# A change to a kernel

A Trainium2 kernel in raw Bass. Each change is traced through the code before it is run; then its result is given, and at the end why.

## The inputs

From the reference program:

~~~python
D_MODEL = 1024
BATCH = 1
SEQ = 512
DEPTH = 2
N_BRANCH = 4
BRANCH_WIDTH = 512
CONV_TAPS = 3
SC_WIDTH = BRANCH_WIDTH
NSA_HEADS = 8
NSA_KV_GROUPS = 2
NSA_HPG = NSA_HEADS // NSA_KV_GROUPS
NSA_HEAD_DIM = BRANCH_WIDTH // NSA_HEADS
CMP_BLOCK = 32
CMP_STRIDE = 16
SEL_BLOCK = 64
SEL_TOP_N = 16
SEL_Q_CHUNK = 32
WINDOW = 512
WIN_Q_BLOCK = 128
ROPE_THETA = 500000.0
ROPE_DIM = NSA_HEAD_DIM // 4
FORCE_SCORE = 1.0e4
RET_HEADS = 4
RET_HEAD_DIM = BRANCH_WIDTH // RET_HEADS
RET_CHUNK = 128
RET_THETA = 10000.0
POOL_WINDOWS = (2, 4, 8, 16)
POOL_GROUPS = 4
POOL_GROUP_DIM = BRANCH_WIDTH // POOL_GROUPS
D_FF = 2816
EPS = 1e-6
NEG_INF = -1e30
IN_SPLITS = (3 * SC_WIDTH, NSA_HEADS * NSA_HEAD_DIM, 3 * 2 * NSA_KV_GROUPS * NSA_HEAD_DIM, 3 * NSA_HEADS, 4 * BRANCH_WIDTH, BRANCH_WIDTH, N_BRANCH * D_MODEL)
D_IN = sum(IN_SPLITS)
kernel_name = 'hybrid_gated_parallel_mixer'
_drawn_inputs = setup_inputs
def setup_inputs(seed: int = 0) -> dict:
    key = jax.random.key(seed)
    ks = jax.random.split(key, 21)
    f32 = jnp.float32
    Dh = NSA_HEAD_DIM
    def nrm(k, shape, scale):
        return jax.random.normal(k, shape, f32) * scale
    def gain(k, shape):
        return 1.0 + 0.02 * jax.random.normal(k, shape, f32)
    return {
        'x': nrm(ks[0], (BATCH, SEQ, D_MODEL), 1.0),
        'norm1_g': gain(ks[1], (DEPTH, D_MODEL)),
        'w_in': nrm(ks[2], (DEPTH, D_MODEL, D_IN), D_MODEL ** -0.5),
        'b_gate': nrm(ks[3], (DEPTH, N_BRANCH * D_MODEL), 0.02),
        'sc_conv': nrm(ks[4], (DEPTH, CONV_TAPS, SC_WIDTH), CONV_TAPS ** -0.5),
        'cmp_pe': nrm(ks[5], (DEPTH, CMP_BLOCK, Dh), 0.1),
        'cmp_w1_k': nrm(ks[6], (DEPTH, CMP_BLOCK, Dh, Dh), (CMP_BLOCK * Dh) ** -0.5),
        'cmp_w2_k': nrm(ks[7], (DEPTH, Dh, Dh), Dh ** -0.5),
        'cmp_w1_v': nrm(ks[8], (DEPTH, CMP_BLOCK, Dh, Dh), (CMP_BLOCK * Dh) ** -0.5),
        'cmp_w2_v': nrm(ks[9], (DEPTH, Dh, Dh), Dh ** -0.5),
        'ret_gn_g': gain(ks[10], (DEPTH, BRANCH_WIDTH)),
        'pool_w': nrm(ks[11], (DEPTH, POOL_GROUPS, POOL_GROUP_DIM, POOL_GROUP_DIM), POOL_GROUP_DIM ** -0.5),
        'pool_scale': gain(ks[12], (DEPTH, BRANCH_WIDTH)),
        'w_branch': nrm(ks[13], (DEPTH, N_BRANCH, BRANCH_WIDTH, D_MODEL), BRANCH_WIDTH ** -0.5),
        'w_o': nrm(ks[14], (DEPTH, D_MODEL, D_MODEL), D_MODEL ** -0.5),
        'norm2_g': gain(ks[15], (DEPTH, D_MODEL)),
        'w_up': nrm(ks[16], (DEPTH, D_MODEL, 2 * D_FF), D_MODEL ** -0.5),
        'ffn_conv': nrm(ks[17], (DEPTH, CONV_TAPS, D_FF), CONV_TAPS ** -0.5),
        'w_down': nrm(ks[18], (DEPTH, D_FF, D_MODEL), D_FF ** -0.5),
        'final_norm_g': gain(ks[19], (D_MODEL,)),
    }
def setup_inputs(seed=0):
    import zlib
    import numpy as np
    out = dict(_drawn_inputs(seed))
    spreads = {}
    factors = {'b_gate': 7.152,
     'ret_gn_g': 7.104,
     'pool_scale': 4.795,
     'norm2_g': 2.95,
     'final_norm_g': 8.054,
     'cmp_pe': 5.866,
     'cmp_w1_k': 3.63,
     'cmp_w2_k': 3.745}
    for name, (base, spread) in spreads.items():
        noise = np.random.default_rng([zlib.crc32(name.encode()), seed]).standard_normal(out[name].shape)
        drawn = base * np.exp(spread * noise) if base else spread * noise
        out[name] = jnp.asarray(drawn.astype(out[name].dtype))
    for name, factor in factors.items():
        out[name] = (out[name] * factor).astype(out[name].dtype)
    return out
~~~

## The kernel

This version passes the check below. Parts that the changes do not touch are left out, as marked.

~~~python
import itertools
from contextlib import ExitStack
import numpy as np
import concourse.bass as bass
from concourse import mybir
F32 = mybir.dt.float32
F32R = mybir.dt.float32r
ALU = mybir.AluOpType
ACT = mybir.ActivationFunctionType
AX = mybir.AxisListType
P = 128
S = 512
D = 1024
DC = D // P
LAYERS = 2
BW = 512
BC = BW // P
FF = 2816
FC = FF // P
HEADS, KV_GROUPS, DH = 8, 2, 64
BLOCK, STRIDE = 32, 16
NCMP = (S - BLOCK) // STRIDE + 1
RH, RD = 4, 128
# ... lines 24 to 26 left out
QT = S // P
# ... lines 28 to 36 left out
DG = 3
GROUPS = D0 + DC * DG
assert GROUPS % RING == 0 and J_GROUPS % RING == 0
# ... lines 40 to 66 left out
for _i, _n in enumerate(STEP_SLOT):
# ... lines 68 to 73 left out
    if 1 <= _i <= len(VISITS):
        SIDE[_n].append(("scale", _i - 1))
# ... lines 76 to 124 left out
for _slot in SIDE:
    for _e in _slot:
        if _e[0] in ("scores", "scale"):
# ... lines 128 to 130 left out
        if _e[0] in ("cmp_scores", "cmp_scale", "scale", "ret_end", "ret_state") or _e[0] == "conv" and _e[2] == 1:
# ... lines 132 to 145 left out
VEC, NVEC = _columns([("norm1", DC), ("norm2", DC), ("b_gate", 4 * DC), ("sc_conv", 3 * BC), ("ret_gn", BC),
                      ("pool_scale", BC), ("ffn_conv", 3 * FC), ("pe", BLOCK), ("w2k", DH), ("w2v", DH)])
CON, NCON = _columns([("ident", P), ("swap", P), ("ones", P), ("causal", S), ("cmp_mask", QT * NCMP), ("seen", 1),
                      ("eps", 1), ("cos_a", S), ("sin_a", S), ("cos_c", NCMP), ("sin_c", NCMP), ("cos_r", S),
                      ("sin_r", S), ("pool_fix", 16 * 4)])
def build(nc, xT, weights, vec, w1, pool_w, consts, decay, out):
    with ExitStack() as ctx:
        sem = lambda name: ctx.enter_context(nc.semaphore(name))
        KB = 1024
# ... lines 155 to 160 left out
        xg_hi = at("xg_hi", [P, DC, S], F32R, 16 * KB)
        xg_lo = at("xg_lo", [P, DC, S], F32R, 32 * KB)
# ... lines 163 to 200 left out
        R = W + 32 * KB
# ... lines 202 to 212 left out
        rstd = at("rstd", [P, S], F32, R + 8 * KB)
        ssq = at("ssq", [P, S], F32, R + 10 * KB)
# ... lines 215 to 217 left out
        vc_ = at("vec", [P, NVEC], F32, R3)
# ... lines 219 to 235 left out
        pad_out = small[:, 144:146]
        def C(name, n, rows=P):
            return con[0:rows, CON[name]:CON[name] + n]
        def V(name, i=0, n=1):
            return vc_[:, VEC[name] + i:VEC[name] + i + n]
        ident, swap, ones = C("ident", P), C("swap", P), C("ones", P)
        bank = lambda name: ctx.enter_context(nc.psum_tensor(name, [P, S], F32))
        acc = [bank(f"acc{i}") for i in range(2)]
        s_bank = [bank(f"s{i}") for i in range(2)]
        t_bank = [bank(f"t{i}") for i in range(2)]
# ... lines 246 to 259 left out
        spread_ready = sem("spread_ready")
        vec_ready = sem("vec_ready")
        w2v_ready = sem("w2v_ready")
        w1_ready = [sem("w1k_ready"), sem("w1v_ready")]
        x_in = [sem(f"x_in{c}") for c in range(DC)]
        pool_w_ready = sem("pool_w_ready")
        dec_ready = sem("dec_ready")
        rot_ready = [sem("rot_ready0"), sem("rot_ready1")]
        v_made = sem("v_made")
        a_made = sem("a_made")
        xg_ready = sem("xg_ready")
        ssq_ready = sem("ssq_ready")
        sq_ready = sem("sq_ready")
        root_ready = sem("root_ready")
        inverse_ready = sem("inverse_ready")
        rstd_ready = sem("rstd_ready")
        ssq_zero = sem("ssq_zero")
        tanh_ready = sem("tanh_ready")
        mrg_ready = sem("mrg_ready")
        conv_ready = sem("conv_ready")
        silu_ready = sem("silu_ready")
        act_ready = sem("act_ready")
# ... lines 282 to 287 stand in the diff
            return L * len(S_USES) + S_USES.index(name) + 1
        def t_use(L, name):
            return L * len(T_USES) + T_USES.index(name) + 1
        def v_count(L, name):
            return L * len(V_MADE) + V_MADE.index(name) + 1
        def a_count(L, name):
            return L * len(A_MADE) + A_MADE.index(name) + 1
        def pv_count(L, name):
            return L * len(PV_MADE) + PV_MADE.index(name) + 1
        def s_of(name):
            return s_bank[S_USES.index(name) % 2]
        def t_of(name):
            return t_bank[T_USES.index(name) % 2]
        ROT = {n: i for i, n in enumerate(["k0", "k1", "q0", "q1", "q2", "q3"])}
        for h in range(RH):
            ROT[("rq", h)], ROT[("rk", h)] = 6 + 2 * h, 7 + 2 * h
        ROT_DMA = 16 * (3 * 4 + RH * 2)
        def rot_value(L, name):
            i = ROT[name] // 2
            return L * ROT_DMA + 16 * (4 * (i + 1) if i < 3 else 12 + 2 * (i - 2))
        A_AT = {"k0": 4, "k1": 4, "q0": 6, "q1": 7, "q2": 8, "q3": 9}
        def spread(a, dims):
            return bass.AP(a.tensor, a.offset, [list(a.ap[0]), *dims])
# ... lines 311 to 316 left out
        def _(sp):
            def load_group(g, slot):
                sp.dma_start(w_raw[:, slot, :],
                             weights[bass.ds(g, 1), :, :].rearrange("a p n -> (a p) n")).then_inc(raw_ready[slot], 16)
            def load_groups(L, first, last):
                with sp.Fori(0, (last - first) // RING) as t:
                    for k in range(RING):
                        g = L * GROUPS + t * RING + (first + k)
                        sp.wait_ge(lo_ready, 1 + 2 * (g - (RING - 1)))
                        load_group(g + 0, (first + k) % RING)
            load_group(0, 0)
            sp.dma_start(vc_[:, :], vec[0, :, :]).then_inc(vec_ready, 16)
            for c in range(DC):
                sp.dma_start(x[:, c, :], xT[:, c, :]).then_inc(x_in[c], 16)
            load_group(1, 1)
            squares = CON["causal"]
            sp.dma_start(con[:, 0:squares], consts[:, 0:squares]).then_inc(square_ready, 16)
            load_group(2, 2)
            sp.dma_start(con[:, squares:], consts[:, squares:]).then_inc(con_ready, 16)
            with sp.Fori(0, LAYERS) as L:
                sp.wait_ge(halves, 1 + L * (2 * GROUPS))
                for k in range(RING):
                    g = RING + k
                    sp.wait_ge(lo_ready, 1 + 2 * (L * GROUPS + (g - (RING - 1))))
                    load_group(L * GROUPS + g, g % RING)
                    if k == 2:
                        sp.dma_start(w2v[DH:P, :], vec[bass.ds(L, 1), 0:DH, VEC["w2v"]:VEC["w2v"] + DH].rearrange("a p n -> (a p) n")).then_inc(w2v_ready, 16)
                    if k < 2:
                        sp.dma_start((w1k, w1v)[k][:, :, :],
                                     w1[bass.ds(L * 2 + k, 1), :, :, :].rearrange("a p l n -> (a p) l n")).then_inc(w1_ready[k], 16)
                load_groups(L, 2 * RING, D0 + RING)
                sp.wait_ge(act_ready, 1 + L * FC + FC)
# ... lines 349 to 355 stand in the diff
        def _(pool):
            def low_half(g, slot):
                pool.wait_ge(hi_ready, g)
                for half in range(2):
                    part = slice(half * CH * P // 2, (half + 1) * CH * P // 2)
                    nc.gpsimd.tensor_tensor(w_lo[:, slot, part], w_raw[:, slot, part], w_hi[:, slot, part].bitcast(F32),
                                            ALU.subtract).then_inc(lo_ready, 1)
            pool.wait_ge(lo_ready, 1 + 4)
            low_half(RING, 2)
# ... lines 365 to 370 stand in the diff
                at_g = L * (2 * GROUPS) + 2 * g
                turns = L * (16 * GROUPS // RING) + 16 * ((g + 2) // RING + 1)
                if loop is not None:
                    at_g = at_g + loop * (2 * per)
                    turns = turns + loop * (16 * per // RING)
                slot = (g + 2) % RING
                act.wait_ge(halves, 1 + at_g)
                act.wait_ge(raw_ready[slot], turns)
                nc.scalar.activation(w_hi[:, slot, :], w_raw[:, slot, :], ACT.Copy).then_inc(hi_ready, 1)
            def root(use, L):
                act.wait_ge(s_done, s_use(L, use))
                act.wait_ge(con_ready, 16)
                nc.scalar.activation(root4, s_of(use)[:, 0:QT], ACT.Sqrt, bias=C("eps", 1),
                                     scale=1.0 / D).then_inc(root_ready, 1)
            def root_spread(use, L):
                act.wait_ge(s_done, s_use(L, use))
                nc.scalar.activation(rstd[:, :], s_of(use)[:, :], ACT.Copy).then_inc(rstd_ready, 1)
            def rotate_partners(L, name):
                i = ROT[name]
                dst = rot[:, i % 2, :]
                if isinstance(name, str):
# ... lines 392 to 397 left out
                        act.wait_ge(v_made, v_count(L, before))
                    src = kT[:, int(name[1]), :] if name[0] == "k" else qT[:, int(name[1]), :]
                    for g in range(KV_GROUPS):
                        o = 64 * g
                        act.dma_start(dst[o:o + 8, :], src[o + 8:o + 16, :]).then_inc(rot_ready[i % 2], 16)
                        act.dma_start(dst[o + 8:o + 16, :], src[o:o + 8, :]).then_inc(rot_ready[i % 2], 16)
                else:
                    act.wait_ge(acc_free, 1 + L * TILES + (A_GROUPS + B_TILES.index(name) + 2))
                    before = [n for n, k in ROT.items() if k == i - 2][0]
                    act.wait_ge(v_made, v_count(L, before))
                    src = (rq if name[0] == "rq" else rk)[:, name[1] % 2, :]
                    act.dma_start(dst[0:64, :], src[64:128, :]).then_inc(rot_ready[i % 2], 16)
                    act.dma_start(dst[64:128, :], src[0:64, :]).then_inc(rot_ready[i % 2], 16)
            act.wait_ge(zero_made, 2)
            nc.scalar.activation(pad_out, pad_out, ACT.Sqrt)
            def first_high(g):
                act.wait_ge(raw_ready[g], 16)
                nc.scalar.activation(w_hi[:, g, :], w_raw[:, g, :], ACT.Copy).then_inc(hi_ready, 1)
            first_high(0)
            act.wait_ge(vec_ready, 16)
            for c in range(DC):
                act.wait_ge(x_in[c], 16)
# ... lines 420 to 432 stand in the diff
                        act.wait_ge(acc_free, 1 + L * TILES + g)
                        nc.scalar.activation((k_cmp[:, :], v_cmp[:, :], kT[:, 0, :], kT[:, 1, :])[g - 1], acc[(g - 1) % 2][:, :],
                                             ACT.Copy).then_inc(acc_free, 1)
                    if g == 3:
                        root_spread("spread1", L)
                    for name in ("k0", "k1", "q0", "q1", "q2", "q3"):
                        if A_AT[name] == g - 1:
                            rotate_partners(L, name)
                    if g == 7:
                        act.wait_ge(v_made, v_count(L, "arg"))
                        nc.scalar.activation(hid_a, hid_a, ACT.Tanh, scale=0.7978845608028654).then_inc(a_made, 1)
                    if g == 11:
                        act.wait_ge(acc_free, 1 + L * TILES + 12)
                        nc.scalar.activation(sc[:, 2, :], sc[:, 2, :], ACT.Tanh, scale=0.5).then_inc(a_made, 1)
                for b in range(B_GROUPS):
                    ahead(L, A_GROUPS + b)
                    if 0 < b and B_TILES[b - 1][0] in ("rq", "rk"):
                        rotate_partners(L, B_TILES[b - 1])
                    if b == 0:
                        act.wait_ge(v_made, v_count(L, "win_v"))
                        act.dma_start(rise, bass.AP(decay.tensor, decay.offset, [[0, P], [P * S, RH], [1, P]])).then_inc(dec_ready, 16)
                        act.dma_start(fall, decay.rearrange("h p n -> p h n")[:, :, P - 8:P]).then_inc(dec_ready, 16)
                    if b == 15:
                        act.wait_ge(acc_free, 1 + L * TILES + (A_GROUPS + 15))
                        act.dma_start(sc[:, 3, :].rearrange("p (g n) -> p g n", g=4),
                                      pool_w[bass.ds(L, 1), :, :, :].rearrange("a p g n -> (a p) g n")).then_inc(pool_w_ready, 16)
                    for n in range(4 * b, 4 * b + 4):
                        for e in SIDE[n]:
                            if e[0] == "cmp_scores":
                                act.wait_ge(v_made, v_count(L, e))
                                nc.scalar.activation(cmp_real, cmp_real, ACT.Exp,
                                                     scale=DH ** -0.5).then_inc(a_made, 1)
                            elif e[0] == "scores":
                                qi, _, js = VISITS[e[1]]
                                w = (qi + 1) * P
                                for g in range(KV_GROUPS):
                                    act.wait_ge(s_free, 1 + s_use(L, (*e, g)) + 1)
                                    for i in range(len(js)):
                                        part, c = pr_of(e[1], g)[:, i * w:(i + 1) * w], g * len(js) + i
                                        ins = nc.scalar.activation(part, part, ACT.Exp, bias=nmax[:, c:c + 1], scale=-1.0,
                                                                   accum_out=den[:, c:c + 1])
                                    ins.then_inc(a_made, 1)
                            elif e[0] == "scale":
# ... lines 476 to 478 left out
                                for g in range(KV_GROUPS):
                                    for i in range(len(js)):
                                        part, c = pr_of(e[1], g)[:, i * w:(i + 1) * w], g * len(js) + i
                                        ins = nc.scalar.activation(part, part, ACT.Copy, scale=scl[e[1] % 2][:, c:c + 1])
                                    ins.then_inc(a_made, 1)
                            elif e[0] == "attn_hi":
                                qi = e[1]
                                act.wait_ge(pv_done, pv_count(L, ("values", LAST_VISIT[qi], 1)))
                                nc.scalar.activation(y_hi[1][:, :, qi * P:(qi + 1) * P], o_bank[qi % 2][:, :].rearrange("p (j n) -> p j n", j=BC),
                                                     ACT.Copy).then_inc(a_made, 1)
                            elif e[0] == "ret_turn":
                                act.wait_ge(t_done, t_use(L, e))
                                act.wait_ge(dec_ready, L * 32 + 32)
                                nc.scalar.activation(rv[:, :, :], t_of(e)[:, :].rearrange("p (k n) -> p k n", k=QT), ACT.Copy,
                                                     scale=fall[:, e[1], 7:8]).then_inc(t_free, 1)
                            elif e[0] == "ret_keys":
                                act.wait_ge(t_done, t_use(L, e))
                                nc.scalar.activation(ret_k, t_of(e)[:, 0:3 * P].rearrange("p (c n) -> p c n", c=3), ACT.Copy).then_inc(t_free, 1)
                            elif e[0] == "ret_state":
                                act.wait_ge(s_done, s_use(L, e))
                                nc.scalar.activation(state, s_of(e)[:, 0:3 * P], ACT.Copy, scale=gamma[e[1]] ** P).then_inc(a_made, 1)
                            elif e[0] == "ret_hi":
                                act.wait_ge(v_made, v_count(L, ("ret_end", e[1])))
                                nc.scalar.activation(y_hi[2][:, e[1], :], pT[:, 0, :], ACT.Copy).then_inc(a_made, 1)
                            elif e[0] == "conv" and e[2] == 2:
                                act.wait_ge(v_made, v_count(L, ("conv", e[1], 1)))
                                nc.scalar.activation(y_hi[0][:, e[1], :], sc[:, 2, :], ACT.Copy).then_inc(a_made, 1)
                            elif e[0] == "ret_gate":
                                act.wait_ge(acc_free, 1 + L * TILES + (A_GROUPS + B_TILES.index(("rg", e[1])) + 2))
                                nc.scalar.activation(rg_t[:, :], rg[:, :], ACT.Tanh, scale=0.5).then_inc(a_made, 1)
                            elif e[0] == "ret_values":
                                act.wait_ge(pv_done, pv_count(L, e))
                                nc.scalar.activation(pT[:, 1, :], o_bank[e[1] % 2][:, :], ACT.Square).then_inc(a_made, 1)
                                nc.scalar.activation(pT[:, 0, :], o_bank[e[1] % 2][:, :], ACT.Copy).then_inc(o_free, 1)
                            elif e[0] == "ret_var":
                                act.wait_ge(s_done, s_use(L, e))
                                act.wait_ge(con_ready, 16)
                                nc.scalar.activation(ret_inv, s_of(e)[:, 0:QT], ACT.Sqrt, bias=C("eps", 1),
                                                     scale=1.0 / RD).then_inc(a_made, 1)
                with act.Fori(0, DC) as j:
                    for k in range(J_GROUPS):
                        ahead(L, J0 + k, j, J_GROUPS)
                        if 1 <= k <= 4:
# ... lines 522 to 524 left out
                            nc.scalar.activation(work[:, n, :], work[:, n, :], ACT.Tanh, scale=0.5,
                                                 bias=half_b[:, bass.ds(j + n * DC, 1)]).then_inc(tanh_ready, 1)
                for j in range(DC):
                    ahead(L, O0 + j)
# ... lines 529 to 531 left out
                def up(i, g, loop=None):
                    for k in range(2):
                        if loop is None:
                            ahead(L, g + k)
                        else:
                            ahead(L, g + k, loop, 2 * 3)
                        if i is None and k == 0:
                            act.wait_ge(acc_free, 1 + L * TILES + (TO0 + DC + 1))
                            nc.scalar.activation(work[:, 2 + (DC - 1) % 2, :], x[:, DC - 1, :], ACT.Square).then_inc(sq_ready, 1)
                        if i is None and k == 0:
                            root("sumsq2", L)
                            root_spread("spread2", L)
                        if k == 1:
                            act.wait_ge(conv_ready, L * FC + (1 if i is None else i + 1))
                            nc.scalar.activation(work[:, 2, :], work[:, 1, :], ACT.Tanh, scale=0.5).then_inc(silu_ready, 1)
                up(None, U0)
                with act.Fori(0, (FC - 1) // 3) as t:
                    for k in range(3):
                        up(t * 3 + (k + 1), U0 + 2 + 2 * k, t)
                with act.Fori(0, DC // 2) as t:
                    for k in range(2):
                        for m in range(DG):
                            ahead(L, D0 + DG * k + m, t, 2 * DG)
# ... lines 555 to 564 stand in the diff
            made = {"s": 0, "t": 0, "v": 0}
            class Chain:
                def __init__(self, s):
                    self.s, self.base, self.n = s, 0, 0
                def __call__(self, ins):
                    self.n += 1
                    ins.then_inc(self.s, 1)
                    dve.wait_ge(self.s, self.base + self.n)
                def turn(self, base, n):
                    self.base, self.n, self.per = base, 0, n
                def end(self):
                    assert self.n == self.per, (self.s, self.n)
            then = Chain(chain)
            def split_x(c, gain, x_c, hi, lo):
                then_ = current[0]
                then_(ve.tensor_scalar(hi, x_c, gain, None, ALU.mult))
                ve.scalar_tensor_tensor(out=lo, in0=x_c, scalar=gain, in1=hi.bitcast(F32),
                                        op0=ALU.mult, op1=ALU.subtract).then_inc(xg_ready, 1)
            current = [then]
            for s in (acc_free, s_free, t_free, o_free):
                dve.sem_inc(s, 2)
            for s in (lo_ready, mrg_ready, act_ready):
                dve.sem_inc(s, 1)
            ve.memset(rstd[:, 0:P], 0.0).then_inc(zero_made, 1)
            ve.memset(small[:, :], 0.0).then_inc(zero_made, 1)
            dve.wait_ge(vec_ready, 16)
            def first_low(g):
                dve.wait_ge(hi_ready, g + 1)
                for half in range(2):
                    part = slice(half * CH * P // 2, (half + 1) * CH * P // 2)
                    ve.tensor_tensor(w_lo[:, g, part], w_raw[:, g, part], w_hi[:, g, part].bitcast(F32),
                                     ALU.subtract).then_inc(lo_ready, 1)
            first_low(0)
            for c in range(DC):
                dve.wait_ge(x_hi_ready, c + 1)
                ve.scalar_tensor_tensor(out=xg_lo[:, c, :], in0=x[:, c, :], scalar=V("norm1", c), in1=xg_hi[:, c, :].bitcast(F32),
                                        op0=ALU.mult, op1=ALU.subtract).then_inc(xg_ready, 1)
            first_low(1)
            for c in range(DC):
                dve.wait_ge(sq_ready, c + 1)
                if c == 0:
                    ve.tensor_copy(ssq[:, :], first_sq[:, 0, :]).then_inc(ssq_ready, 1)
                else:
                    dve.wait_ge(ssq_ready, c)
                    ve.tensor_tensor(ssq[:, :], ssq[:, :], first_sq[:, c, :], ALU.add).then_inc(ssq_ready, 1)
            CHAIN0 = then.n
            SSQ0 = DC
            with dve.Fori(0, LAYERS) as L:
                then.turn(CHAIN0 + L * CHAIN_LAYER, CHAIN_LAYER)
                current[0] = then
                def take(T, out, in1=None, op=ALU.mult, count=None):
                    dve.wait_ge(halves, 1 + L * (2 * GROUPS) + 2 * (T + 1))
                    ve.tensor_tensor(out, acc[T % 2][0:out.shape[0], :], rstd[0:out.shape[0], :], op).then_inc(acc_free, 1)
# ... lines 618 to 620 left out
                def s_end(ins, name, wait=False):
                    made["s"] += 1
                    assert S_USES.index(name) + 1 == made["s"], name
# ... lines 624 to 628 left out
                def t_end(ins, name):
                    made["t"] += 1
                    assert T_USES.index(name) + 1 == made["t"], name
                    ins.then_inc(t_free, 1)
                def v_end(ins, name, wait=False):
                    made["v"] += 1
                    assert V_MADE.index(name) + 1 == made["v"], name
# ... lines 636 to 638 left out
                def inverse_root(n):
                    use, spread_ = f"sumsq{n + 1}", f"spread{n + 1}"
# ... lines 641 to 667 left out
                def windows(src, dst, name):
                    view = src.rearrange("p (m h l q) -> p q h m l", h=STRIDE // 4, l=2, q=2)
                    pe_ = V("pe", 0, BLOCK).rearrange("p (a h l q) -> p q a h l", a=2, l=2, q=2)
# ... lines 671 to 693 left out
                dve.wait_ge(vec_ready, L * 16 + 16)
                then(ve.tensor_scalar(half_b, V("b_gate", 0, 4 * DC), 0.5, None, ALU.mult))
# ... lines 696 to 701 left out
                then(ve.tensor_tensor(k_cmp[:, :], k_cmp[:, :], rstd[:, :], ALU.mult))
                windows(k_cmp[:, :], win_k, "win_k")
                then(ve.tensor_tensor(v_cmp[:, :], v_cmp[:, :], rstd[:, :], ALU.mult))
                for i in range(KV_GROUPS):
                    dve.wait_ge(acc_free, 1 + L * TILES + (i + 4))
                    v_end(ve.tensor_tensor(kT[:, i, :], kT[:, i, :], rstd[:, :], ALU.mult), f"k{i}_scaled", wait=True)
# ... lines 708 to 741 left out
                v_end(ve.scalar_tensor_tensor(out=center[:, :], in0=ones, scalar=-1.0 / RD, in1=ident, op0=ALU.mult, op1=ALU.add), "center")
                dve.wait_ge(halves, 1 + L * (2 * GROUPS) + 24)
# ... lines 744 to 755 left out
                def cmp_scores(e):
# ... lines 757 to 762 left out
                    v_end(ve.tensor_tensor(cmp_real, cmp_real, c_max.unsqueeze(2).to_broadcast([P, HEADS, NCMP]),
                                           ALU.subtract), e)
# ... lines 765 to 785 left out
                def scale(e):
# ... lines 787 to 802 left out
                def attn_lo(e):
                    qi = e[1]
                    src = o_bank[qi % 2][:, :].rearrange("p (j n) -> p j n", j=BC)
                    hi, lo = (y[1][:, :, qi * P:(qi + 1) * P] for y in (y_hi, y_lo))
                    dve.wait_ge(a_made, a_count(L, ("attn_hi", qi)))
                    ve.tensor_tensor(lo, src, hi.bitcast(F32), ALU.subtract).then_inc(o_free, 1)
# ... lines 809 to 813 left out
                def ret_mask(e):
                    then(ve.tensor_scalar(mask, C("causal", S)[:, S - P:S], -1.0, 1.0, ALU.mult, ALU.min))
                    then(ve.tensor_tensor(mask, mask, ident, ALU.add))
# ... lines 817 to 839 left out
                def ret_end(e):
# ... lines 841 to 844 left out
                    s_end(ve.scalar_tensor_tensor(out=o, in0=o, scalar=V("ret_gn", h), in1=s_of(("ret_spread", h))[:, :],
                                                  op0=ALU.mult, op1=ALU.mult), ("ret_spread", h), wait=True)
                    v_end(ve.scalar_tensor_tensor(out=o, in0=o, scalar=0.5, in1=rg[:, :], op0=ALU.mult, op1=ALU.mult), e, wait=True)
                def ret_split(e):
                    dve.wait_ge(a_made, a_count(L, ("ret_hi", e[1])))
                    then(ve.tensor_tensor(y_lo[2][:, e[1], :], pT[:, 0, :], y_hi[2][:, e[1], :].bitcast(F32), ALU.subtract))
                def pool(e):
                    g = e[1]
                    s_wait(e)
                    sc_ = V("pool_scale", g)
                    hi, lo = y_hi[3][:, g, :], y_lo[3][:, g, :]
                    then(ve.tensor_scalar(hi, s_of(e)[:, :], sc_, None, ALU.mult))
                    s_end(ve.scalar_tensor_tensor(out=lo, in0=s_of(e)[:, :], scalar=sc_, in1=hi.bitcast(F32),
                                                  op0=ALU.mult, op1=ALU.subtract), e)
                def conv(e):
                    j, part = e[1], e[2]
                    t, y, b = sc[:, 1, :], sc[:, 2, :], sc[:, 3, :]
                    tap = lambda k: V("sc_conv", 3 * j + k)
                    hi, lo = y_hi[0][:, j, :], y_lo[0][:, j, :]
# ... lines 864 to 873 left out
                    elif part == 2:
                        if j == B_TILES[-1][1]:
                            then(ve.tensor_copy(hi, y))
                    else:
                        if j != B_TILES[-1][1]:
                            dve.wait_ge(a_made, a_count(L, ("conv", j, 2)))
                        then(ve.tensor_tensor(lo, y, hi.bitcast(F32), ALU.subtract))
                def mean(e):
# ... lines 882 to 888 left out
                    if part == 3:
# ... lines 890 to 892 left out
                        v_end(ve.scalar_tensor_tensor(out=pooled[g], in0=src, scalar=1.0 / n, in1=u, op0=ALU.mult, op1=ALU.subtract),
                              ("u", g), wait=True)
                steps = {"gate": gate, "cmp_keys": cmp_keys, "cmp_scores": cmp_scores, "scores": scores, "turn": turn, "attn_lo": attn_lo,
                         "cmp_turn": cmp_turn, "cmp_scale": cmp_scale, "scale": scale, "ret_scores": ret_scores, "ret_mask": ret_mask,
# ... lines 897 to 911 left out
                v_end(ve.memset(ssq[:, :], 0.0), "branches")
                with dve.Fori(0, DC) as j:
# ... lines 914 to 916 left out
                    for n in range(4):
                        dve.wait_ge(halves, 1 + L * (2 * GROUPS) + j * (2 * J_GROUPS) + (2 * J0 + 2 * (n + 1)))
                        ve.tensor_tensor(work[:, n, :], acc[n % 2][:, :], rstd[:, :], ALU.mult).then_inc(acc_free, 1)
                        dve.wait_ge(acc_free, 1 + L * TILES + j * 8 + (TJ0 + n + 2))
                    for n in range(4):
                        dve.wait_ge(tanh_ready, L * (4 * DC) + j * 4 + (n + 1))
                        dve.wait_ge(halves, 1 + L * (2 * GROUPS) + j * (2 * J_GROUPS) + (2 * J0 + 8 + (n + 1)))
# ... lines 924 to 928 left out
                    hi, lo = mrg_hi[:, bass.ds(j, 1), :], mrg_lo[:, bass.ds(j, 1), :]
                    src = work[:, 0:1, :]
                    alone(dve)
                    cj(ve.tensor_copy(hi, src))
                    ve.tensor_tensor(lo, src, hi.bitcast(F32), ALU.subtract).then_inc(mrg_ready, 1)
                    cj.end()
                def add_square(buf, value, c):
                    dve.wait_ge(sq_ready, value)
                    dve.wait_ge(ssq_ready, value - 1)
                    ve.tensor_tensor(ssq[:, :], ssq[:, :], work[:, buf, :], ALU.add).then_inc(ssq_ready, 1)
                dve.wait_ge(v_made, v_count(L, "branches"))
                for j in range(DC):
                    T = TO0 + j
                    dve.wait_ge(halves, 1 + L * (2 * GROUPS) + 2 * (O0 + j + 1))
# ... lines 943 to 945 left out
                    split_x(j, V("norm2", j), x[:, j, :], xg_hi[:, j, :], xg_lo[:, j, :])
# ... lines 947 to 949 left out
                def up(i, T_gate, cf, halves_gate, acc_gate):
                    u, c, t, v = (work[:, k, :] for k in range(4))
                    tap = lambda k: (V("ffn_conv", 3 * i + k) if isinstance(i, int)
                                     else vc_[:, bass.ds(i * 3 + (VEC["ffn_conv"] + k), 1)])
                    dve.wait_ge(act_ready, 1 + L * FC + i)
                    dve.wait_ge(halves, 1 + halves_gate)
                    ve.tensor_tensor(u, acc[0][:, :], rstd[:, :], ALU.mult).then_inc(acc_free, 1)
# ... lines 957 to 964 left out
                    ve.tensor_tensor(v, acc[1][:, :], rstd[:, :], ALU.mult).then_inc(acc_free, 1)
                    dve.wait_ge(acc_free, 1 + acc_gate + 1)
                    cf(ve.tensor_tensor(t, t, v, ALU.mult))
                    if isinstance(i, int):
                        hi, lo, t3 = act_hi[:, i, :], act_lo[:, i, :], t
                    else:
                        hi, lo, t3 = act_hi[:, bass.ds(i, 1), :], act_lo[:, bass.ds(i, 1), :], work[:, 2:3, :]
                    alone(dve)
                    cf(ve.tensor_copy(hi, t3))
                    ve.tensor_tensor(lo, t3, hi.bitcast(F32), ALU.subtract).then_inc(act_ready, 1)
                inverse_root(1)
                assert made == {"s": len(S_USES), "t": len(T_USES), "v": len(V_MADE)}
                up(0, TU0, then, L * (2 * GROUPS) + 2 * (U0 + 1), L * TILES + (TU0 + 2))
                then.end()
                alone(dve)
                with dve.Fori(0, (FC - 1) // 3) as t:
                    cf = Chain(chain_f)
                    cf.turn((L * ((FC - 1) // 3) + t) * CHAIN_F, CHAIN_F)
                    for k in range(3):
                        i = t * 3 + (k + 1)
                        up(i, None, cf, L * (2 * GROUPS) + t * 12 + (2 * U0 + 4 * (k + 1) + 2),
                           L * TILES + t * 6 + (TU0 + 2 * (k + 1) + 2))
                    cf.end()
                dve.wait_ge(vec_ready, L * 16 + 32)
                dve.wait_ge(act_ready, 1 + L * FC + FC)
                ve.memset(ssq[:, :], 0.0).then_inc(ssq_zero, 1)
                dve.wait_ge(ssq_zero, L + 1)
                alone(dve)
                with dve.Fori(0, DC // 2) as t:
                    cd = Chain(chain_d)
                    cd.turn((L * (DC // 2) + t) * CHAIN_D, CHAIN_D)
                    current[0] = cd
                    for k in range(2):
                        c = t * 2 + k
                        x_c = x[:, bass.ds(c, 1), :]
                        a3 = acc[k][:, :].unsqueeze(1)
                        dve.wait_ge(halves, 1 + L * (2 * GROUPS) + t * (4 * DG) + (2 * D0 + 2 * DG * (k + 1)))
# ... lines 1002 to 1015 stand in the diff
        def _(pe):
            mm = nc.tensor.matmul
            used = {"s": 0, "t": 0}
            pe.sem_inc(halves, 1)
            pe.wait_ge(zero_made, 1)
            for _ in range(14):
                mm(acc[1][:, 0:P], rstd[:, 0:P], rstd[:, 0:P], start=True, stop=True)
            def product(tile, slot, chunk, right_hi, right_lo, first, last):
                w_h, w_l = (w[:, slot, chunk * P:(chunk + 1) * P] for w in (w_hi, w_lo))
                mm(tile, w_h, right_hi, start=first, stop=False)
                mm(tile, w_h, right_lo, start=False, stop=False)
                return mm(tile, w_l, right_hi, start=False, stop=last)
            with pe.Fori(0, LAYERS) as L:
                used.update(s=0, t=0)
                def group_here(g, loop=None, per=0):
                    v = L * GROUPS + (g + 1)
                    if loop is not None:
                        v = v + loop * per
                    pe.wait_ge(hi_ready, v)
                    pe.wait_ge(lo_ready, 2 * v)
                def second_half(g, loop=None, per=0):
                    v = L * GROUPS + (g + 1)
# ... lines 1038 to 1045 left out
                def quarter(g, q, tile, wait=False, loop=None, per=0, done=1):
                    if q == 2:
                        second_half(g, loop, per)
                    for c in (2 * q, 2 * q + 1):
                        if wait:
                            pe.wait_ge(xg_ready, L * 16 + (c + 1 + wait - 1))
                        ins = product(tile[:, :], g % RING, c, xg_hi[:, c, :], xg_lo[:, c, :], c == 0, c == CH - 1)
# ... lines 1053 to 1059 left out
                def s_begin(name):
                    used["s"] += 1
                    assert S_USES.index(name) + 1 == used["s"], name
                    pe.wait_ge(s_free, 1 + L * len(S_USES) + S_USES.index(name))
                    return s_of(name)
                def t_begin(name):
                    used["t"] += 1
                    assert T_USES.index(name) + 1 == used["t"], name
                    pe.wait_ge(t_free, 1 + L * len(T_USES) + T_USES.index(name))
# ... lines 1069 to 1071 left out
                def sum_squares(use, value):
# ... lines 1073 to 1075 left out
                    for t in range(QT):
                        ins = mm(b[:, t:t + 1], ssq[:, t * P:(t + 1) * P], ones[:, 0:1], start=True, stop=True)
                    ins.then_inc(s_done, 1)
                def spread_root(use, value):
# ... lines 1080 to 1082 left out
                    for t in range(QT):
                        ins = nc.tensor.transpose(b[:, t * P:(t + 1) * P], spread(root4[:, t:t + 1], [[0, P]]), ident)
# ... lines 1085 to 1099 left out
                def turn4(name, src):
                    b = t_begin(name)
                    last_wait()
                    for k in range(QT):
                        ins = nc.tensor.transpose(b[:, k * P:(k + 1) * P], src[:, k * P:(k + 1) * P], ident)
                    ins.then_inc(t_done, 1)
                for g, name in enumerate(A_TILES):
# ... lines 1107 to 1116 left out
                    if g == 8:
# ... lines 1118 to 1121 left out
                        for i in range(KV_GROUPS):
                            ins = mm(b[DH * i:DH * i + DH, 0:NCMP], V("w2k", 0, DH)[0:DH, :], hid[0:DH, i * NCMP:(i + 1) * NCMP],
# ... lines 1124 to 1141 left out
                def gate(e):
# ... lines 1143 to 1145 left out
                    for k in range(QT):
                        ins = nc.tensor.transpose(b[:, k * P:k * P + 32], sc[0:32, 2, k * P:(k + 1) * P], ident[0:32, 0:32])
# ... lines 1148 to 1160 left out
                def cmp_scores(e):
# ... lines 1162 to 1166 left out
                    for g in range(KV_GROUPS):
                        ins = nc.tensor.transpose(b[:, g * P:(g + 1) * P], cmp_s[:, g, qi * P:(qi + 1) * P], ident)
# ... lines 1169 to 1180 left out
                def turn(e):
                    qi, _, js = VISITS[e[1]]
                    for g in range(KV_GROUPS):
                        pe.wait_ge(a_made, a_count(L, ("scale", e[1], g)))
                        b = t_begin((*e, g))
                        last_wait()
                        for k in range((qi + 1) * len(js)):
                            ins = nc.tensor.transpose(b[:, k * P:(k + 1) * P], pr_of(e[1], g)[:, k * P:(k + 1) * P], ident)
# ... lines 1189 to 1208 left out
                def cmp_turn(e):
# ... lines 1210 to 1212 left out
                    for g in range(KV_GROUPS):
                        ins = nc.tensor.transpose(b[:, g * P:(g + 1) * P], cmp_p[:, 4 * g:4 * g + 4, :].rearrange("p h n -> p (h n)"), ident)
                    ins.then_inc(t_done, 1)
                def ret_turn(e):
                    pe.wait_ge(acc_free, 1 + L * TILES + (A_GROUPS + B_TILES.index(("rv", e[1])) + 2))
# ... lines 1218 to 1224 left out
                def ret_keys(e):
# ... lines 1226 to 1228 left out
                    for c in range(QT - 1):
                        ins = nc.tensor.transpose(b[:, c * P:(c + 1) * P], rk[:, e[1] % 2, c * P:(c + 1) * P], ident)
# ... lines 1231 to 1267 left out
                def ret_spread(e):
# ... lines 1269 to 1271 left out
                    for t in range(QT):
                        ins = nc.tensor.transpose(b[:, t * P:(t + 1) * P], spread(ret_inv[:, t:t + 1], [[0, P]]), ident)
# ... lines 1274 to 1333 left out
                        tile_free(TU0 + 2 + k, t, 6)
                        projection(U0 + 2 + k, acc[k % 2], loop=t, per=6)
                with pe.Fori(0, DC // 2) as t:
                    for k in range(2):
                        tile_free(TD0 + k, t, 2)
                        for c in range(FC):
                            g = D0 + DG * k + c // CH
                            if c % CH == 0:
                                group_here(g, t, 2 * DG)
                            if c % CH == CH // 2:
                                second_half(g, t, 2 * DG)
                            if c == 0:
                                pe.wait_ge(act_ready, 1 + L * FC + (FC - 1))
                            if c == FC - 1:
                                pe.wait_ge(act_ready, 1 + L * FC + FC)
                            ins = product(acc[k][:, :], g % RING, c % CH, act_hi[:, c, :], act_lo[:, c, :], c == 0, c == FC - 1)
                            if c % 4 == 3 or c == FC - 1:
                                ins.then_inc(halves, 1)
            pe.wait_ge(ssq_ready, LAYERS * 16 + DC)
            pe.wait_ge(s_free, 1 + LAYERS * len(S_USES))
            for t in range(QT):
# ... lines 1355 to 1363 stand in the diff
    def put(name, a):
        con[0:a.shape[0], CON[name]:CON[name] + a.shape[1]] = a
    put("ident", np.eye(P, dtype=np.float32))
    swap = np.zeros((P, P), np.float32)
    for o in (0, 64):
        for i in range(8):
            swap[o + i, o + 8 + i] = swap[o + 8 + i, o + i] = 1
    put("swap", swap)
    put("ones", np.ones((P, P), np.float32))
    p, f = np.arange(P)[:, None], np.arange(S)[None, :]
    put("causal", np.where(f - (S - P) > p, NEG, 0).astype(np.float32))
    ends = np.arange(NCMP) * STRIDE + BLOCK - 1
    for qi in range(QT):
        m = np.where(ends[None, :] <= qi * P + p, 0, NEG).astype(np.float32)
        con[:, CON["cmp_mask"] + qi * NCMP:CON["cmp_mask"] + (qi + 1) * NCMP] = m
    put("seen", (p >= BLOCK - 1).astype(np.float32))
    con[:, CON["eps"]] = EPS
    def angles(theta, half, pos):
        inv = np.power(np.float32(theta), -np.arange(half, dtype=np.float32) / np.float32(half))
        a = (pos.astype(np.float32)[None, :] * inv[:, None]).astype(np.float32)
        return np.cos(a).astype(np.float32), np.sin(a).astype(np.float32)
# ... lines 1385 to 1404 left out
def _weights(w_in, w_branch, w_o, w_up, w_down):
# ... lines 1406 to 1426 left out
    return np.stack([*a, *b, *js, *_tiles(w_o), *ups, *downs]).reshape(GROUPS, P, CH * P)
def kernel(**inputs):
# ... lines 1429 to 1432 left out
    groups = [_weights(*(i[k][l] for k in ("w_in", "w_branch", "w_o", "w_up", "w_down"))) for l in range(LAYERS)]
# ... lines 1434 to 1438 left out
    vec = np.zeros((LAYERS + 1, P, NVEC), np.float32)
    for l in range(LAYERS):
        parts = {"norm1": cols(i["norm1_g"][l], DC), "norm2": cols(i["norm2_g"][l], DC), "b_gate": cols(i["b_gate"][l], 4 * DC),
# ... lines 1442 to 1444 left out
        for name, a in parts.items():
            vec[l, 0:a.shape[0], VEC[name]:VEC[name] + a.shape[1]] = a
    vec[LAYERS, :, 0:DC] = cols(i["final_norm_g"], DC)
    arrays["vec"] = vec
    arrays["w1"] = np.stack([pairs(i[k][l]) for l in range(LAYERS) for k in ("cmp_w1_k", "cmp_w1_v")])
# ... lines 1450 to 1458 left out
~~~

## The check

Each version is built for the chip and then run in the instruction-level simulator with its race detector on. The run must end, and the outputs must be finite and agree with the reference within bounds. A version can fail by a data race, a semaphore race, a deadlock, NaN or inf, wrong values, a read of memory that it has not written, or a refusal by the build. The simulator fills memory that was never written with NaN and refuses most reads of bytes that still belong to an earlier tile.

## Change 1, to the kernel above

~~~diff
--- before.py
+++ after.py
@@ -282,6 +282,9 @@
         y_ready = sem("y_ready")
         stored = sem("stored")
         passed = sem("passed")
+        late_ready = sem("late_ready")
+        late_done = sem("late_done")
+        LATE = (3, 7)
         chain = sem("chain")
         chain_j, chain_f, chain_d = sem("chain_j"), sem("chain_f"), sem("chain_d")
         def s_use(L, name):
@@ -349,7 +352,10 @@
                 sp.dma_start(vc_[:, :], vec[bass.ds(L + 1, 1), :, :].rearrange("a p n -> (a p) n")).then_inc(vec_ready, 16)
                 load_groups(L, D0 + RING, GROUPS + RING)
             for c in range(DC):
-                sp.wait_ge(y_ready, c + 1)
+                if c in LATE:
+                    sp.wait_ge(late_done, LATE.index(c) + 1)
+                else:
+                    sp.wait_ge(y_ready, len([k for k in range(c + 1) if k not in LATE]))
                 sp.dma_start(out[:, c, :], x[:, c, :]).then_inc(stored, 16)
             sp.wait_ge(stored, 16 * DC)
         @block.gpsimd
@@ -365,6 +371,9 @@
             with pool.Fori(0, LAYERS * GROUPS // RING - 1) as t:
                 for k in range(RING):
                     low_half(t * RING + (RING + k + 1), k)
+            pool.wait_ge(late_ready, len(LATE) + 1)
+            for c in LATE:
+                nc.gpsimd.tensor_tensor(x[:, c, :], x[:, c, :], ssq[:, :], ALU.mult).then_inc(late_done, 1)
         @block.scalar
         def _(act):
             def ahead(L, g, loop=None, per=0):
@@ -420,13 +429,10 @@
                 nc.scalar.activation(xg_hi[:, c, :], x[:, c, :], ACT.Copy, scale=V("norm1", c)).then_inc(x_hi_ready, 1)
             first_high(1)
             for c in range(DC):
-                if c == 2:
-                    first_high(2)
                 nc.scalar.activation(first_sq[:, c, :], x[:, c, :], ACT.Square).then_inc(sq_ready, 1)
             with act.Fori(0, LAYERS) as L:
                 for g in range(A_GROUPS):
-                    if g:
-                        ahead(L, g)
+                    ahead(L, g)
                     if g == 3:
                         root("sumsq1", L)
                     if 1 <= g <= 4:
@@ -555,10 +561,16 @@
                         act.wait_ge(acc_free, 1 + L * TILES + t * 2 + (TD0 + k + 2))
                         act.wait_ge(con_ready, 16)
                         nc.scalar.activation(work[:, 2 + k, :], x[:, bass.ds(t * 2 + k, 1), :], ACT.Square).then_inc(sq_ready, 1)
-                ahead(L, GROUPS)
+            nc.scalar.activation(pad_out, pad_out, ACT.Sqrt)
             act.wait_ge(s_done, LAYERS * len(S_USES) + 1)
             nc.scalar.activation(rstd[:, 0:QT], s_bank[0][:, 0:QT], ACT.Sqrt, bias=C("eps", 1),
                                  scale=1.0 / D).then_inc(root_ready, 1)
+            act.wait_ge(vec_ready, 16 * (LAYERS + 1))
+            act.wait_ge(xg_ready, LAYERS * 16 + DC)
+            for c in LATE:
+                nc.scalar.activation(x[:, c, :], x[:, c, :], ACT.Copy, scale=V("norm1", c)).then_inc(late_ready, 1)
+            act.wait_ge(spread_ready, 2)
+            nc.scalar.activation(ssq[:, :], t_bank[1][:, :], ACT.Copy).then_inc(late_ready, 1)
         @block.vector
         def _(dve):
             ve = nc.vector
@@ -1002,14 +1014,16 @@
                         ve.scalar_tensor_tensor(out=x_c, in0=a3, scalar=0.5, in1=x_c,
                                                 op0=ALU.mult, op1=ALU.add).then_inc(acc_free, 1)
                         dve.wait_ge(acc_free, 1 + L * TILES + t * 2 + (TD0 + k + 2))
+                        gain, hi, lo = vc_[:, bass.ds(c + VEC["norm1"], 1)], xg_hi[:, bass.ds(c, 1), :], xg_lo[:, bass.ds(c, 1), :]
+                        cd(ve.tensor_scalar(hi, x_c, gain, None, ALU.mult))
                         add_square(2 + k, L * 16 + t * 2 + (SSQ0 + DC + k + 1), None)
-                        split_x(c, vc_[:, bass.ds(c + VEC["norm1"], 1)], x_c,
-                                xg_hi[:, bass.ds(c, 1), :], xg_lo[:, bass.ds(c, 1), :])
+                        ve.scalar_tensor_tensor(out=lo, in0=x_c, scalar=gain, in1=hi.bitcast(F32),
+                                                op0=ALU.mult, op1=ALU.subtract).then_inc(xg_ready, 1)
                     cd.end()
             dve.wait_ge(root_ready, 2 * LAYERS + 1)
             ve.reciprocal(rstd[:, 0:QT], rstd[:, 0:QT]).then_inc(mean_ready, 1)
             dve.wait_ge(spread_ready, 1)
-            for c in range(DC):
+            for c in (c for c in range(DC) if c not in LATE):
                 ve.scalar_tensor_tensor(out=x[:, c, :], in0=x[:, c, :], scalar=V("norm1", c), in1=s_bank[1][:, :],
                                         op0=ALU.mult, op1=ALU.mult).then_inc(y_ready, 1)
         @block.tensor
@@ -1355,9 +1369,10 @@
                 ins = mm(s_bank[0][:, t:t + 1], ssq[:, t * P:(t + 1) * P], ones[:, 0:1], start=True, stop=True)
             ins.then_inc(s_done, 1)
             pe.wait_ge(mean_ready, 1)
-            for t in range(QT):
-                ins = nc.tensor.transpose(s_bank[1][:, t * P:(t + 1) * P], spread(rstd[:, t:t + 1], [[0, P]]), ident)
-            ins.then_inc(spread_ready, 1)
+            for b in (s_bank[1], t_bank[1]):
+                for t in range(QT):
+                    ins = nc.tensor.transpose(b[:, t * P:(t + 1) * P], spread(rstd[:, t:t + 1], [[0, P]]), ident)
+                ins.then_inc(spread_ready, 1)
 CHAIN_LAYER, CHAIN_J, CHAIN_F, CHAIN_D = 175, 4, 15, 2
 def _constants():
     con = np.zeros((P, NCON), np.float32)
~~~

### Trace

1. The hunks in order.
 - Semaphores `late_ready` and `late_done`, and `LATE = (3, 7)`, are added.
 - SP store loop: chunks 3 and 7 wait on `late_done`, the rest on a recounted `y_ready`.
 - Pool tail: waits `late_ready` 3, then writes `x` chunks 3 and 7 as `x * ssq`.
 - ACT start: `first_high(2)` goes, and `ahead(L, 0)` now runs.
 - ACT end: `ahead(L, GROUPS)` goes. Added are a Sqrt on `pad_out`, two waits, two scaled copies of `x` and a copy `t_bank[1]` to `ssq`.
 - DVE down loop: the `hi` product moves before `add_square`.
 - DVE tail: skips chunks 3 and 7.
 - PE tail: transposes into `s_bank[1]` and then `t_bank[1]`, with two increments of `spread_ready`.

2. SP counts. The DVE generator yields 0, 1, 2, 4, 5, 6, so `y_ready` reaches 6. SP waits: c=0:1, c=1:2, c=2:3, c=3: `late_done` 1, c=4: 4 (0, 1, 2, 4), c=5:5, c=6:6, c=7: `late_done` 2. Pool increments `late_done` for 3, then 7. Each count names the right chunk. `stored` still totals 16*DC. Closed.

3. Is group 2 still converted, once and in time? `ahead(L, g)` converts group g+2. The initial loads fill slots 0, 1, 2, the conversions `first_high(0)`, `first_high(1)` remain, and ring length 3 agrees with `low_half(RING, 2)`. At L=0, g=0: slot 2, `halves >= 1`, `raw_ready[2] >= 16*(2//3+1) = 16`. `pe.sem_inc(halves, 1)` is the first PE action and depends on nothing; the load is issued by SP before its loop. `hi_ready` becomes 3, which Pool's `low_half(RING, 2)` waits for. Pool's earlier wait `lo_ready >= 5` is 1 + 2 + 2 from DVE, whose `first_low(1)` needs only `hi_ready` 2. No cycle.

4. Layer boundary. The old `ahead(0, GROUPS)` waited `halves >= 1 + 2*GROUPS` and turns `16*((GROUPS+2)//3 + 1)`. The new `ahead(1, 0)` waits `halves >= 1 + 2*GROUPS` and turns `16*GROUPS/3 + 16`. `assert GROUPS % RING == 0` makes these equal. The order is the same, since it was the last thing in layer 0 and is the first in layer 1. The write of `w_hi` slot 2 still follows PE's last product of group GROUPS-1.

5. Last layer. The extra group 2*GROUPS+2 is no longer converted, so `hi_ready` ends at 2*GROUPS+2. Does anyone need more? Pool's last trip has t = 2*GROUPS/3 - 2, k = 2: argument 3t+6 = 2*GROUPS. PE's `group_here` tops at 2*GROUPS. SP's last load g = 2*GROUPS+2 waits `lo_ready >= 1 + 4*GROUPS`. The low halves give 1 + 2*(2*GROUPS), exactly that. All are met.
 That last load's `raw_ready[2]` is now waited on by nobody. It writes `w_raw` slot 2 after the last low half there, and no later instruction reads that slot, so no access conflicts. Only that nobody waits on this last increment is left, which the Trainium skill does not describe as an error.

6. What else did the removed wait on `halves` protect? The next real ACT write is `rstd[:, 0:QT]`, after `s_done >= LAYERS*len(S_USES)+1`. PE issues that final sum after `ssq_ready >= 40`, which DVE reaches only after its last reads of `rstd` and `acc`. Covered.
 The new Sqrt acts on `pad_out = small[:, 144:146]`, zeroed by DVE and waited through `zero_made` 2. The same instruction already stands at the start. Whether another name overlaps columns 144:146 is in left-out lines; no printed line writes them again.

7. DVE down loop. Per k: x is updated with an `acc_free` increment and DVE waits for it. Then `cd(tensor_scalar(hi...))`, one chain count and its wait; then `add_square`; then the `lo` instruction with `xg_ready`. Chain calls per trip: k=0 and k=1, total 2 = `CHAIN_D`, so `cd.end()` holds. Shapes stay [P,1,S].
 Can the earlier write of `xg_hi` hit a reader? PE reads `xg_hi` in projections, and `halves` for this down tile comes after all up projections in PE order; matmuls complete in program order by the Trainium skill's TensorE page. ACT's Square only reads x and writes `work[2+k]`, so the dropped `sq_ready` wait guarded nothing for `hi`.
 `add_square` values: L=0, t=0, k=0 gives 17; L=1, t=3, k=1 gives 16+6+18 = 40. Unchanged.
 `work[2+k]` is rewritten at t+1 only after the t+1 `acc_free`, which follows both adds of trip t on DVE. Closed.

8. ACT writes `x` chunks 3 and 7. `vec_ready >= 48`: initial 16, plus 16 in each of two layers, so the final norm vector is in `vc_`. `xg_ready >= 40`: 8 initial plus 16 per layer for two layers, so every DVE read of `x` in the split is complete, including c=7. ACT's own Square reads precede in its strict FIFO, and their results were consumed before `s_done`. DVE's tail touches the other six chunks only. The scale operand is a [P,1] AP of `vc_`, as already used for `xg_hi`. `con_ready` for eps was waited in the loop.

9. `t_bank[1]` written by PE with no `t_free` wait: is an earlier reader still active? Readers are DVE and ACT (`ret_keys`). PE waits `mean_ready`, raised by DVE's reciprocal after `root_ready`, raised by ACT's final Sqrt. Both engines run strict FIFO and both increments follow all their earlier bank reads. So the write is ordered behind both, through `mean_ready`. The printed banks acc, s and t are separate tensors.
 During the write DVE may read `s_bank[1]` after `spread_ready` 1. That is a different bank, so the Trainium skill's PSUM collision rule is not met. ACT reads `t_bank[1]` after `spread_ready` 2, once the last transpose is complete. The only increments are PE's two, in order.

10. `ssq` overwritten by ACT. PE's last read is the final sum, awaited through `s_done`; DVE's last write precedes it through `ssq_ready` 40. Its contents become the spread inverse root. PE's transposes read `rstd[:, t:t+1]` after the reciprocal, and nobody rewrites `rstd` afterwards.

11. Pool tail. `late_ready` counts 1, 2 from the x copies and 3 from the `ssq` copy, all on ACT in order; Pool waits 3. Both operands are fp32 SBUF [P,S], legal on GpSimd, and no PSUM is touched. Each of the two Pool instructions uses its own chunk, and `ssq` is only read, so no Q7 core reads what another wrote. Value: (x*g)*rstd equals the DVE form to rounding.

12. Cycle at the tail? ACT root, DVE reciprocal, PE transposes, ACT copy, Pool product, SP store: a line, not a loop. SP stores 0 to 2 need only DVE, and nothing waits on `stored` except SP.

13. Weighing. No fault was found. The riskiest new access is PE's write of `t_bank[1]` without `t_free`; `pe.wait_ge(mean_ready, 1)` closes it. The residue is the unwaited last weight load and the hidden layout of `small`. The forecast is a pass.

Verdict before the run: it passes the check (chance of passing: 86 in 100).

### Result

The version passed the check.

## Why change 1 passed

A near version failed with a data race:

~~~text
PsumBankConflict: PSUM bank conflict (core 0): Activation READ(s1) and the earlier DVE READ(s1) both use PSUM bank 3, partitions 0-31, and nothing orders them: the earlier instruction is DVE instruction #1725 and engine Activation is only synchronized with DVE instructions through #1719.
[cut]
~~~

From that version to this one:

~~~diff
--- before.py
+++ after.py
@@ -570,6 +570,6 @@
             for c in LATE:
                 nc.scalar.activation(x[:, c, :], x[:, c, :], ACT.Copy, scale=V("norm1", c)).then_inc(late_ready, 1)
-            act.wait_ge(spread_ready, 1)
-            nc.scalar.activation(ssq[:, :], s_bank[1][:, :], ACT.Copy).then_inc(late_ready, 1)
+            act.wait_ge(spread_ready, 2)
+            nc.scalar.activation(ssq[:, :], t_bank[1][:, :], ACT.Copy).then_inc(late_ready, 1)
         @block.vector
         def _(dve):
@@ -1370,7 +1370,8 @@
             ins.then_inc(s_done, 1)
             pe.wait_ge(mean_ready, 1)
-            for t in range(QT):
-                ins = nc.tensor.transpose(s_bank[1][:, t * P:(t + 1) * P], spread(rstd[:, t:t + 1], [[0, P]]), ident)
-            ins.then_inc(spread_ready, 1)
+            for b in (s_bank[1], t_bank[1]):
+                for t in range(QT):
+                    ins = nc.tensor.transpose(b[:, t * P:(t + 1) * P], spread(rstd[:, t:t + 1], [[0, P]]), ident)
+                ins.then_inc(spread_ready, 1)
 CHAIN_LAYER, CHAIN_J, CHAIN_F, CHAIN_D = 175, 4, 15, 2
 def _constants():
~~~

The easiest place to break is the tail, where the inverse root spread across partitions has two readers. DVE's six products read it from `s_bank[1]`, and ACT copies it into `ssq`. In this version ACT reads its own copy: PE fills `s_bank[1]` and then `t_bank[1]`, and ACT waits `act.wait_ge(spread_ready, 2)` before it reads `t_bank[1][:, :]`.

The near version had ACT read `s_bank[1]` after `spread_ready` 1, the same value that releases DVE. The message names Activation READ(s1) and DVE READ(s1) on PSUM bank 3, with ACT synchronized only through DVE instruction #1719 and not through #1725. #1725 is likely one of the six products. The data is only read, but the rule covers reads too: the Trainium skill's PSUM page says two engines on one bank and quadrant at once collide, ScalarE read with VectorE read included.

The new bank has no pending user. PE writes it after `pe.wait_ge(mean_ready, 1)`, raised by DVE's reciprocal, which waits for ACT's last Sqrt through `root_ready`. Both engines' earlier reads of `t_bank[1]` come before those instructions in their queues.

Pool multiplies only after `late_ready` 3, so the two x copies and the `ssq` copy are complete.

The trace in hindsight. The forecast was right. Step 9 decided it: it places DVE's late reads in `s_bank[1]` and ACT's in `t_bank[1]`, and orders the write of `t_bank[1]` through `mean_ready`. It tests the other bank only against PE's write, and does not state that an ACT read beside a DVE read of one bank would itself collide, which is what the near version shows.

Step 1 is false in "two waits": ACT's tail gains three, on `vec_ready`, `xg_ready` and `spread_ready`; the later steps use all three.

Step 6 left the layout of `small` open, and step 5 the last weight load, whose increment of `raw_ready[2]` nobody waits on. The pass settles both for the simulator; on a chip neither is run.

To carry over. When a second engine is given a read of a PSUM bank that another engine is still reading, check that a wait orders the two reads or that each has its own bank: on one bank and quadrant, two reads collide as well.
